# A change to a kernel

A Trainium2 kernel in raw Bass. Each change is traced through the code before it is run; then its result is given, and at the end why.

## The inputs

From the reference program:

~~~python
D_MODEL = 2048
BATCH = 1
SEQ = 256
DEPTH = 1
CHUNK = 64
Q_BLOCK = 128
N_MIXERS = 3
D_FF = 5632
FFN_RESIDUAL_WEIGHT = 0.5
RMS_EPS = 1e-6
A_HEADS = 8
A_QK_DIM = D_MODEL // (2 * A_HEADS)
A_V_DIM = D_MODEL // A_HEADS
A_IN = 2 * A_HEADS * A_QK_DIM + 2 * A_HEADS * A_V_DIM + 2 * A_HEADS
B_HEADS = 16
B_HEAD_DIM = D_MODEL // B_HEADS
B_IN = 3 * B_HEADS * B_HEAD_DIM + B_HEADS
C_HEADS = 4
C_K_DIM = D_MODEL // (2 * C_HEADS)
C_V_DIM = D_MODEL // C_HEADS
C_GATE_RANK = 16
C_GATE_TEMP = 16.0
C_IN = 2 * C_HEADS * C_K_DIM + 2 * C_HEADS * C_V_DIM + C_GATE_RANK
N_LAYERS_A = len(range(0, DEPTH, N_MIXERS))
N_LAYERS_B = len(range(1, DEPTH, N_MIXERS))
N_LAYERS_C = len(range(2, DEPTH, N_MIXERS))
kernel_name = "hybrid_mlstm_fox_gla_macaron_trunk"
_drawn_inputs = setup_inputs
def setup_inputs(seed: int = 0) -> dict:
    key = jax.random.key(seed)
    ks = jax.random.split(key, 24)
    f32 = jnp.float32
    nrm = lambda k, shape, fan_in: jax.random.normal(k, shape, f32) * (fan_in ** -0.5)
    gain = lambda k, shape: 1.0 + 0.02 * jax.random.normal(k, shape, f32)
    x = jax.random.normal(ks[0], (BATCH, SEQ, D_MODEL), f32)
    ffn_norm = gain(ks[1], (DEPTH, 2, D_MODEL))
    ffn_w_in = nrm(ks[2], (DEPTH, 2, D_MODEL, 2 * D_FF), D_MODEL)
    ffn_w_out = nrm(ks[3], (DEPTH, 2, D_FF, D_MODEL), D_FF)
    mix_norm = gain(ks[4], (DEPTH, D_MODEL))
    a_w_in = nrm(ks[5], (N_LAYERS_A, D_MODEL, A_IN), D_MODEL)
    a_b_if = jnp.concatenate([
        -2.0 + 0.1 * jax.random.normal(ks[6], (N_LAYERS_A, A_HEADS), f32),
        3.0 + 0.1 * jax.random.normal(ks[7], (N_LAYERS_A, A_HEADS), f32)], axis=-1)
    a_head_norm = gain(ks[8], (N_LAYERS_A, A_HEADS * A_V_DIM))
    a_w_out = nrm(ks[9], (N_LAYERS_A, A_HEADS * A_V_DIM, D_MODEL), A_HEADS * A_V_DIM)
    b_w_in = nrm(ks[10], (N_LAYERS_B, D_MODEL, B_IN), D_MODEL)
    b_b_f = 2.0 + 0.1 * jax.random.normal(ks[11], (N_LAYERS_B, B_HEADS), f32)
    b_w_out = nrm(ks[12], (N_LAYERS_B, B_HEADS * B_HEAD_DIM, D_MODEL), B_HEADS * B_HEAD_DIM)
    c_w_in = nrm(ks[13], (N_LAYERS_C, D_MODEL, C_IN), D_MODEL)
    c_w_alpha = nrm(ks[14], (N_LAYERS_C, C_GATE_RANK, C_HEADS * C_K_DIM), C_GATE_RANK)
    c_b_alpha = 0.1 * jax.random.normal(ks[15], (N_LAYERS_C, C_HEADS * C_K_DIM), f32)
    c_head_norm = gain(ks[16], (N_LAYERS_C, C_HEADS * C_V_DIM))
    c_w_out = nrm(ks[17], (N_LAYERS_C, C_HEADS * C_V_DIM, D_MODEL), C_HEADS * C_V_DIM)
    final_norm = gain(ks[18], (D_MODEL,))
    return {"x": x, "ffn_norm": ffn_norm, "ffn_w_in": ffn_w_in, "ffn_w_out": ffn_w_out,
            "mix_norm": mix_norm, "a_w_in": a_w_in, "a_b_if": a_b_if, "a_head_norm": a_head_norm,
            "a_w_out": a_w_out, "b_w_in": b_w_in, "b_b_f": b_b_f, "b_w_out": b_w_out,
            "c_w_in": c_w_in, "c_w_alpha": c_w_alpha, "c_b_alpha": c_b_alpha,
            "c_head_norm": c_head_norm, "c_w_out": c_w_out, "final_norm": final_norm}
def setup_inputs(seed=0):
    import zlib
    import numpy as np
    out = dict(_drawn_inputs(seed))
    spreads = {}
    factors = {'ffn_norm': 4.062, 'a_head_norm': 5.997, 'final_norm': 2.839}
    for name, (base, spread) in spreads.items():
        noise = np.random.default_rng([zlib.crc32(name.encode()), seed]).standard_normal(out[name].shape)
        drawn = base * np.exp(spread * noise) if base else spread * noise
        out[name] = __import__('jax').numpy.asarray(drawn.astype(out[name].dtype))
    for name, factor in factors.items():
        out[name] = (out[name] * factor).astype(out[name].dtype)
    return out
~~~

## The kernel

This version passes the check below. Parts that the changes do not touch are left out, as marked.

~~~python
from contextlib import ExitStack
import concourse.bass as bass
from concourse import mybir
F32 = mybir.dt.float32
F32R = mybir.dt.float32r
I32 = mybir.dt.int32
ALU = mybir.AluOpType
ACT = mybir.ActivationFunctionType
AXX = mybir.AxisListType.X
P = 128
F_AT = 32
COLS = 512
# ... lines 13 to 23 stand in the diff
                  a_w_out, final_norm, out):
    _, SEQ, D = x.shape
    FF = ffn_w_out.shape[2]
    HEADS = a_b_if.shape[1] // 2
    QK = D // (2 * HEADS)
    VD = D // HEADS
    TT = SEQ // P
    KD, KF = D // P, FF // P
    ND, NF = D // COLS, FF // COLS
    GD, GF = KD // GK, KF // GK
    NQ, NV = HEADS * QK // COLS, HEADS * VD // COLS
    K_SCALE = QK ** -0.5
    GKT = F_AT // HEADS
    assert TT == 2 and QK == P and VD == 2 * P and GD == 8 and GD % RING == 0 and 2 * GF % RING == 0
# ... lines 38 to 55 left out
    SILUS = (0, NF + NV)
    HALF_K = KD // 2
    GROUPS = NF - 1
    PAIR_UNITS = len(UNITS) * GROUPS
    PAIR_HALVES = 2 * ITEMS * GROUPS
# ... lines 61 to 64 left out
    def item(group, u):
        return ITEMS * group + FIRST_ITEM[u]
    def halves(i, n):
        return PAIR_HALVES * i + 2 * n
    def landings(i, n):
        return 16 * (i * len(range(n % SLOTS, PAIR_UNITS, SLOTS)) + n // SLOTS + 1)
    with ExitStack() as ctx:
        def sb(name, shape, dt=F32):
            return ctx.enter_context(nc.sbuf_tensor(name, shape, dt))
        def sem(name):
            return ctx.enter_context(nc.semaphore(name))
        h = sb("h", [P, TT, D])
        u_hi = sb("u_hi", [P, KD, SEQ], F32R)
        u_lo = sb("u_lo", [P, KD, SEQ], F32R)
        raw = sb("raw", [P, RING, GK, COLS])
        w_hi = sb("w_hi", [P, RING, GK, COLS], F32R)
        w_lo = sb("w_lo", [P, RING, GK, COLS], F32R)
# ... lines 82 to 89 stand in the diff
        newton = sb("newton", [P, 4, 2 * TT])
        rstd = sb("rstd", [P, 4, TT])
        with ExitStack() as mixer_place:
            def mx(name, shape, dt=F32):
                return mixer_place.enter_context(nc.sbuf_tensor(name, shape, dt))
            y_hi = mx("y_hi", [P, KD, SEQ], F32R)
            y_lo = mx("y_lo", [P, KD, SEQ], F32R)
# ... lines 97 to 99 left out
            heads_out = mx("heads_out", [P, TT, COLS])
# ... lines 101 to 111 left out
        with ExitStack() as pair_place:
            def pp(name, shape, dt=F32):
                return pair_place.enter_context(nc.sbuf_tensor(name, shape, dt))
            g32 = pp("g32", [P, KF, SEQ])
            mixed = pp("mixed", [P, 4, COLS])
            s_hi = pp("s_hi", [P, 4, SEVENS, P], F32R)
            s_lo = pp("s_lo", [P, 4, SEVENS, P], F32R)
            d_hi = pp("d_hi", [P, 2, PLAINS, P], F32R)
            d_lo = pp("d_lo", [P, 2, PLAINS, P], F32R)
            raw_more = pp("raw_more", [P, 4, COLS])
            w_hi_more = pp("w_hi_more", [P, 4, COLS], F32R)
            w_lo_more = pp("w_lo_more", [P, 4, COLS], F32R)
        with ExitStack() as side_place:
            def sp_(name, shape, dt=F32):
# ... lines 126 to 132 stand in the diff
            def hd(name, shape, dt=F32):
                return hidden_place.enter_context(nc.sbuf_tensor(name, shape, dt))
            g_lo = hd("g_lo", [P, KF, SEQ], F32R)
            g_hi = hd("g_hi", [P, KF, SEQ], F32R)
        GWS = 2 * KD * HEADS + P
        with ExitStack() as gate_place:
            def gp(name, shape, dt=F32):
                return gate_place.enter_context(nc.sbuf_tensor(name, shape, dt))
            gp("gate_pad", [P, 2 * KF, SEQ])
            gw = gp("gw", [P, GWS])
# ... lines 143 to 152 stand in the diff
        floor_t = sb("floor_t", [P, TT, HEADS])
        den = sb("den", [P, TT])
        den_inv = sb("den_inv", [P, TT])
        head_sq = sb("head_sq", [P, TT])
        head_newton = sb("head_newton", [P, 2 * TT])
        head_rstd = sb("head_rstd", [P, TT])
# ... lines 159 to 161 left out
        raw_slots = [blocks(raw, 0), blocks(raw, 1), raw_more[:, :, :]]
        hi_slots = [blocks(w_hi, 0), blocks(w_hi, 1), w_hi_more[:, :, :]]
        lo_slots = [blocks(w_lo, 0), blocks(w_lo, 1), w_lo_more[:, :, :]]
        acc = ctx.enter_context(nc.psum_tensor("acc", [P, 2 * TT, COLS], F32))
        aux = [ctx.enter_context(nc.psum_tensor(f"aux{i}", [P, COLS], F32)) for i in range(4)]
        bcast_ps, scores_ps, num_ps, turn_ps = aux
        den_ps = bcast_ps[:, SEQ:SEQ + TT]
        p2, p4, p6, p7 = (acc[:, n, :] for n in range(4))
        p5, p3, p1 = aux[0][:, :], aux[1][:, :], aux[2][:, :]
# ... lines 171 to 176 left out
        raw_landed = [sem(f"raw_landed{i}") for i in range(RING)]
        left_landed = [sem(f"left_landed{i}") for i in range(SLOTS)]
        right_landed = [sem(f"right_landed{i}") for i in range(SLOTS)]
        pair_high = sem("pair_high")
# ... lines 181 to 186 stand in the diff
        first_kept = sem("first_kept")
        right_summed = sem("right_summed")
        drained = sem("drained")
        hidden_turned = sem("hidden_turned")
# ... lines 191 to 196 left out
        granules_used = sem("granules_used")
# ... lines 198 to 203 left out
        silu_ready = sem("silu_ready")
# ... lines 205 to 207 left out
        gains_ready = sem("gains_ready")
# ... lines 209 to 233 left out
        w_in = [ffn_w_in[0, i].rearrange("(k p) n -> p k n", p=P) for i in range(2)]
# ... lines 235 to 243 left out
        def _(sp):
            def load(w, g, more, k0, col):
                if g >= RING:
                    sp.wait_ge(low_ready, g - RING + 1 + more)
# ... lines 248 to 254 left out
            def load_groups(i):
                for group in range(GROUPS):
                    for u, (kind, k) in enumerate(UNITS):
                        n = len(UNITS) * group + u
                        s = n % SLOTS
                        if n >= SLOTS:
                            pu = (u - SLOTS) % len(UNITS)
                            pg = (n - SLOTS) // len(UNITS)
                            sp.wait_ge(pair_low, halves(i, item(pg, pu) + 1))
# ... lines 264 to 267 left out
                        at = (group + 1) * COLS
# ... lines 269 to 275 left out
                        sp.dma_start(raw_slots[s][:, 2:4], right).then_inc(right_landed[s], 16)
            def load_out(i):
                for q in range(RING):
                    sp.wait_ge(pair_low, PAIR_HALVES * (i + 1) - RING + q + 1)
# ... lines 280 to 313 left out
        def _(pool):
# ... lines 315 to 317 left out
            nc.gpsimd.affine_select(out=ident[:, :], in_=ident[:, :], compare_op=ALU.not_equal, fill=1.0,
                                    base=0, pattern=[[-1, P]], channel_multiplier=1)\
                .then_inc(consts_ready, 1)
            pool.wait_ge(x_landed[ND - 1], 16)
# ... lines 322 to 327 stand in the diff
                k0, col = n // 2 * GKT, 2 * (NQ + NV) * COLS + n % 2 * HEADS
                pool.dma_start(gw[:, n * F_AT:(n + 1) * F_AT].rearrange("p (k h) -> p k h", h=HEADS),
                               mix_in[:, k0:k0 + GKT, col:col + HEADS]).then_inc(gw_landed, 16)
# ... lines 331 to 335 left out
            def keep(r, n):
                pool.wait_ge(tile_ready, r - R_HID1 + 1)
                nc.gpsimd.tensor_copy(h[:, :, n * COLS:(n + 1) * COLS], tile[:, :, :])\
# ... lines 339 to 341 left out
            for hd_ in range(HEADS):
                pool.wait_ge(decay_ready, hd_ + 1)
                for at in (0, 2 * P):
                    last = nc.gpsimd.affine_select(out=decay[:, at:at + P], in_=decay[:, at:at + P],
                                                   compare_op=ALU.is_ge, fill=0.0, base=0,
                                                   pattern=[[1, P]], channel_multiplier=-1)
# ... lines 348 to 353 stand in the diff
            pool.wait_ge(final_gain_landed, 16)
            for n in range(ND):
                cols = slice(n * COLS, (n + 1) * COLS)
                for t in range(TT):
                    if n == ND - 1:
                        pool.wait_ge(last_ready, t + 1)
                    elif t == 0:
                        pool.wait_ge(tile_ready, R_H3 + n - R_HID1 + 1)
                    last = nc.gpsimd.tensor_tensor(h[:, t, cols], tile[:, t, :], final_gain[:, cols],
# ... lines 363 to 366 left out
        def _(pe):
            def matmuls(c, ring, k, kk, t, granules, s_hi, s_lo):
                tok = slice(t * P, (t + 1) * P)
                for n, (s, w) in enumerate(((s_hi, w_hi), (s_hi, w_lo), (s_lo, w_hi))):
# ... lines 371 to 384 left out
            def turn(r, more, half, src=None, ps=None):
# ... lines 386 to 390 left out
                for kk in range(2):
                    for t in range(TT):
                        a, at = (2 * half + kk) * P, kk * SEQ + t * P
# ... lines 394 to 396 left out
            def chunk_turn(c, g, granules, s_hi, s_lo, r, gm=0, rm=0, wait_from=None):
# ... lines 398 to 403 left out
                else:
                    run(c, g, gm, 4, wait_from, granules, s_hi, s_lo)
                    pe.wait_ge(turned_low, 2 * turn_no(r) + 1 + 2 * rm)
                    run(c, g, gm, wait_from, wait_from + 1, granules, s_hi, s_lo)
                    pe.wait_ge(turned_low, 2 * turn_no(r) + 2 + 2 * rm)
                    run(c, g, gm, wait_from + 1, granules, granules, s_hi, s_lo)
            def turn_hidden(i, j, half):
                if half == 0:
                    pe.wait_ge(tile_ready, R_HID[i] + j - R_HID1 + 1)
                if i or j or half:
                    pe.wait_ge(hidden_kept, 2 * (NF * i + j) + half)
                for kk in range(2):
                    for t in range(TT):
                        a, at = (2 * half + kk) * P, kk * SEQ + t * P
                        mm = nc.tensor.transpose(turn_ps[:, at:at + P], tile[:, t, a:a + P], ident[:, :])
                mm.then_inc(hidden_turned, 1)
            def product(bank, side_hi, side_lo, wide_hi, wide_lo, start, stop):
                nc.tensor.matmul(bank, side_hi, wide_hi, start=start, stop=False)
                nc.tensor.matmul(bank, side_hi, wide_lo, start=False, stop=False)
                return nc.tensor.matmul(bank, side_lo, wide_hi, start=False, stop=stop)
            T0, T1 = slice(0, P), slice(P, SEQ)
# ... lines 425 to 477 stand in the diff
                pe.wait_ge(sides_low, 2 * i + 2)
                for group in range(GROUPS):
                    for u, (kind, k) in enumerate(UNITS):
                        if kind == "plain":
# ... lines 482 to 489 stand in the diff
                for b in range(BLOCKS):
                    pe.wait_ge(hidden_low, BLOCKS * i + b + 1)
                    run(c, g, 0, 2 * b, 2 * b + 2, GF, g_hi, g_lo)
                    if b < 2:
                        turn_hidden(i, NF - 1, b)
            def ffn_out_turned():
                ffn_out_first(0)
                pe.wait_ge(drained, DRAINS * GROUPS)
                for n in range(1, ND):
                    chunk_turn(C_FFN_OUT[0] + n, G_FFN_OUT[0] + n * GF, GF, g_hi, g_lo, R_H1 + n - 1)
            def ffn_out_last():
                c, g = C_FFN_OUT[1], G_FFN_OUT[1]
                ffn_out_first(1)
                for n in range(1, ND):
                    if n >= 2:
                        pe.wait_ge(tile_ready, R_H3 + n - 2 - R_HID1 + 1)
                    run(c + n, g + n * GF, 0, 0, GF if n < ND - 1 else GF - RING, GF, g_hi, g_lo)
# ... lines 507 to 526 left out
            pe.wait_ge(gains_ready, 1)
# ... lines 528 to 551 left out
            for k in range(KD):
                for n, (w, s) in enumerate(((gw_hi, u_hi), (gw_hi, u_lo), (gw_lo, u_hi))):
                    at = k // GKT * 2 * F_AT + k % GKT * HEADS
# ... lines 555 to 593 left out
            def head_sums(hd_):
                pe.wait_ge(weighted_ready, hd_ + 1)
                cols = slice(hd_ * VD, (hd_ + 1) * VD)
                for t, parts in ((0, ((0, 0),)), (1, ((P, 0), (2 * P, 1)))):
                    for n, (at, s) in enumerate(parts):
                        first, last = n == 0, n == len(parts) - 1
# ... lines 600 to 634 left out
        def _(act):
# ... lines 636 to 648 left out
            def high(r, half, dst, gain, ps=None):
                act.wait_ge(turned, 2 * turn_no(r) + half + 1)
                ps = turn_ps if ps is None else ps
                for kk in range(2):
                    last = nc.scalar.activation(dst[:, kk], ps[:, kk * SEQ:(kk + 1) * SEQ], ACT.Copy,
                                                scale=gains[:, gain + kk:gain + kk + 1])
# ... lines 655 to 658 left out
            def square(norm, n, r):
# ... lines 660 to 663 left out
                for t in range(TT):
                    if r == R_H3 + ND - 1:
                        act.wait_ge(last_ready, t + 1)
                    src = h[:, t, n * COLS:(n + 1) * COLS] if r is None else tile[:, t, :]
                    done = TT * (ND * norm + n) + t
                    if done:
                        act.wait_ge(squared, done)
                    nc.scalar.activation(scratch[:, :], src, ACT.Square,
                                         accum_out=squares[:, norm, t, n:n + 1]).then_inc(squared, 1)
            def silu_first(i):
# ... lines 674 to 677 left out
                for t in range(TT):
                    last = nc.scalar.activation(tile[:, t, :], acc[:, TT * (C_FFN[i] % 2) + t, :], ACT.Silu,
                                                scale=rstd[:, 2 * i, t:t + 1])
                last.then_inc(silu_ready, 1)
            def silu(i, group):
                act.wait_ge(drained, DRAINS * (GROUPS * i + group) + 3)
                for t in range(TT):
                    last = nc.scalar.activation(tile[:, t, :], tile[:, t, :], ACT.Silu,
                                                scale=rstd[:, 2 * i, t:t + 1])
                last.then_inc(silu_ready, 1)
            def free(i, n, half):
                if n >= SLOTS:
                    act.wait_ge(pair_used, halves(i, n - SLOTS) + half + 1)
                elif n < 2:
                    act.wait_ge(granules_used, G_FFN_OUT[i] - RING + 2 * n + half + 1)
                else:
                    act.wait_ge(sides_summed, 2 * i + 2)
            def high_plain(i, group, u, half):
                n, unit = item(group, u), len(UNITS) * group + u
                landed = right_landed if half else left_landed
                act.wait_ge(landed[unit % SLOTS], landings(i, unit))
                free(i, n, half)
                at = slice(2 * half, 2 * half + 2)
                nc.scalar.activation(hi_slots[n % SLOTS][:, at], raw_slots[unit % SLOTS][:, at], ACT.Copy)\
                    .then_inc(pair_high, 1)
            def high_straight(i, group, u):
                n, unit = item(group, u), len(UNITS) * group + u
                act.wait_ge(left_landed[unit % SLOTS], landings(i, unit))
                act.wait_ge(right_landed[unit % SLOTS], landings(i, unit))
# ... lines 707 to 718 stand in the diff
                k = 4 * j + 2 * half
# ... lines 720 to 726 stand in the diff
            def high_sides(i):
                act.wait_ge(sides_summed, 2 * i + 1)
                nc.scalar.activation(s_hi[:, :, :, :], s_sum[:, :, :, :], ACT.Copy).then_inc(sides_high, 1)
            def high_differences(i):
                act.wait_ge(sides_summed, 2 * i + 2)
                nc.scalar.activation(d_hi[:, :, :, :], d_sum[:, :, :, :], ACT.Copy).then_inc(sides_high, 1)
            def ffn_in(i):
# ... lines 734 to 737 left out
                split(g + GD, 3, 5)
                high_sides(i)
                split(g + GD, 5, 6)
# ... lines 741 to 783 stand in the diff
                high_hidden(i, 0)
                split_out(i, 0, 2)
                high_hidden(i, 1)
                split_out(i, 2, 3)
                silu(i, GROUPS - 1)
# ... lines 789 to 800 left out
                for n in range(1, ND):
# ... lines 802 to 804 left out
                    if i == 0:
# ... lines 806 to 810 left out
                        if n == 1:
                            act.wait_ge(patterns_ready, 1)
                            act.wait_ge(gw_landed, 16 * 2 * KD // GKT)
                            nc.scalar.activation(gw_hi[:, :], gw[:, :], ACT.Copy).then_inc(gw_high_ready, 1)
# ... lines 815 to 830 left out
            nc.scalar.activation(gains[:, 0:KD], acc[:, 0, 0:KD], ACT.Copy).then_inc(gains_ready, 1)
            act.wait_ge(gains_ready, 1)
# ... lines 833 to 842 left out
            nc.scalar.activation(gains[:, KD:], bcast_ps[:, 0:3 * KD], ACT.Copy).then_inc(gains_ready, 1)
            ffn_in(0)
            ffn_out(0)
            def store_qk(n, half):
                act.wait_ge(turned, 2 * turn_no(R_QK + n) + half + 1)
                dst, head = (q_t, 4 * n) if n < NQ else (k_t, 4 * (n - NQ))
                nc.scalar.activation(dst[:, head + 2 * half], turn_ps[:, 0:SEQ], ACT.Copy,
                                     scale=1.0 if n < NQ else K_SCALE).then_inc(turned_high, 1)
            first_chunk(G_MIX, 1, R_H1 + ND - 1, GAIN_MIX)
            for n in range(1, 5):
# ... lines 853 to 858 left out
                if n == 4:
                    act.wait_ge(stab_turned, 1)
                    for t in range(TT):
                        at = (2 * t + 1) * HEADS
                        last = nc.scalar.activation(floor_t[:, t, :], bcast_ps[:, at:at + HEADS], ACT.Exp,
                                                    scale=-1.0)
# ... lines 865 to 877 left out
            def store_v(n):
                g_end = G_MIX + (5 + n) * GD
                act.wait_ge(granules_used, g_end)
                for t in range(TT):
                    last = nc.scalar.activation(v[:, t, n * COLS:(n + 1) * COLS],
                                                acc[:, TT * ((C_MIX + 4 + n) % 2) + t, :], ACT.Copy,
                                                scale=rstd[:, 1, t:t + 1])
# ... lines 885 to 900 left out
            def sigmoid(p):
# ... lines 902 to 904 left out
                for t in range(TT):
                    last = nc.scalar.activation(tile[:, t, :], acc[:, TT * (c % 2) + t, :], ACT.Sigmoid,
                                                scale=rstd[:, 1, t:t + 1])
# ... lines 908 to 957 left out
        def _(dve):
# ... lines 959 to 975 left out
            def low(r, half, hi, lo, gain, ps=None):
                dve.wait_ge(turned_high, 2 * turn_no(r) + half + 1)
                ps = turn_ps if ps is None else ps
                for kk in range(2):
                    last = nc.vector.scalar_tensor_tensor(
# ... lines 981 to 987 left out
            def inverse_root(y, x_, half_):
# ... lines 989 to 993 left out
                for step in range(3):
                    for t in range(n):
                        last = nc.vector.scalar_tensor_tensor(
# ... lines 997 to 999 left out
                    last = nc.vector.scalar_tensor_tensor(out=y, in0=term, scalar=1.5, in1=y,
# ... lines 1001 to 1004 left out
            def rms(norm, t0=0, t1=TT):
                dve.wait_ge(squared, TT * ND * (norm + 1) - TT + t1)
                link(nc.vector.tensor_reduce(mean_sq[:, norm, t0:t1], squares[:, norm, t0:t1, :], AXX,
                                             ALU.add))
                link(nc.vector.tensor_scalar(mean_sq[:, norm, t0:t1], mean_sq[:, norm, t0:t1], 1.0 / D,
                                             EPS, ALU.mult, ALU.add))
                inverse_root(rstd[:, norm, t0:t1], mean_sq[:, norm, t0:t1], newton[:, norm, 2 * t0:2 * t1])\
                    .then_inc(rstd_ready, 1)
            def gate_first(i):
                dve.wait_ge(granules_used, G_FFN_OUT[i])
                dve.wait_ge(silu_ready, SILUS[i] + 1)
                for t in range(TT):
                    last = nc.vector.scalar_tensor_tensor(
# ... lines 1018 to 1020 left out
            def gate_hidden(i, group):
                dve.wait_ge(drained, DRAINS * (GROUPS * i + group) + 5)
                dve.wait_ge(silu_ready, SILUS[i] + group + 2)
                for t in range(TT):
                    last = nc.vector.scalar_tensor_tensor(
# ... lines 1026 to 1072 stand in the diff
            def drain_left(i, group):
                dve.wait_ge(pair_used, halves(i, item(group, 7)) + 1)
                dve.wait_ge(hidden_turned, 2 * (NF * i + group) + 2)
                dve.wait_ge(drained, DRAINS * (GROUPS * i + group) + 2)
                nc.vector.tensor_tensor(tile[:, :, :], acc[:, 0:2, :], sums[:, 0:2, :], ALU.add)\
                    .then_inc(drained, 1)
            def drain_right(i, group):
                dve.wait_ge(right_summed, GROUPS * i + group + 1)
                dve.wait_ge(drained, DRAINS * (GROUPS * i + group) + 3)
                nc.vector.tensor_tensor(sums[:, 1:3], aux[0][:, None, :].to_broadcast([P, 2, COLS]),
                                        sums[:, 1:3], ALU.add).then_inc(drained, 1)
            def drain_last(i, group):
                dve.wait_ge(pair_used, halves(i, item(group, 7)) + 2)
                dve.wait_ge(drained, DRAINS * (GROUPS * i + group) + 4)
                nc.vector.tensor_tensor(sums[:, 2], p3, sums[:, 2], ALU.add).then_inc(drained, 1)
# ... lines 1088 to 1100 left out
            def sum_differences():
                for b in range(2):
                    ks = slice(b * HALF_K + SEVENS, (b + 1) * HALF_K)
                    last = nc.vector.tensor_tensor(d_sum[:, b], u_all[:, ks, 0:P], u_all[:, ks, P:SEQ],
                                                   ALU.subtract)
                last.then_inc(sides_summed, 1)
            def low_sides(i):
                dve.wait_ge(sides_high, 2 * i + 1)
                nc.vector.tensor_tensor(s_lo[:, :, :, :], s_sum[:, :, :, :], s_hi[:, :, :, :].bitcast(F32),
                                        ALU.subtract).then_inc(sides_low, 1)
            def low_differences(i):
                dve.wait_ge(sides_high, 2 * i + 2)
                nc.vector.tensor_tensor(d_lo[:, :, :, :], d_sum[:, :, :, :], d_hi[:, :, :, :].bitcast(F32),
                                        ALU.subtract).then_inc(sides_low, 1)
            def add_residual(c, g_end, r, n, factor, norm):
# ... lines 1116 to 1122 left out
                elif norm > 1:
                    dve.wait_ge(kept, ND * (norm - 1))
                for t in range(TT):
                    last = nc.vector.scalar_tensor_tensor(
                        out=tile[:, t, :], in0=acc[:, TT * (c % 2) + t, :], scalar=factor,
                        in1=h[:, t, n * COLS:(n + 1) * COLS], op0=ALU.mult, op1=ALU.add)
                last.then_inc(tile_ready, 1)
            def ffn_in(i):
# ... lines 1131 to 1134 left out
                sum_differences()
                split(g + GD, 4, 5)
                low_sides(i)
                split(g + GD, 5, 6)
# ... lines 1139 to 1182 stand in the diff
                                        g_hi[:, 4 * b:4 * b + 4].bitcast(F32), ALU.subtract)\
                    .then_inc(hidden_low, 1)
            def ffn_out(i):
                c, g, r = C_FFN_OUT[i], G_FFN_OUT[i], R_HID[i] + NF - 1
                low_hidden(i, 0)
                split(g, 0, 2)
                drain_left(i, GROUPS - 1)
                low_hidden(i, 1)
                split(g, 2, 3)
                drain_right(i, GROUPS - 1)
                drain_last(i, GROUPS - 1)
                split(g, 3, 4)
                gate_hidden(i, GROUPS - 1)
# ... lines 1196 to 1198 left out
                for n in range(1, ND):
                    c, g, r = c + 1, g + GF, r + 1
                    split(g, 0, 3)
                    if i == 0:
# ... lines 1203 to 1208 left out
                        if n == 1:
                            dve.wait_ge(gw_high_ready, 1)
                            nc.vector.tensor_tensor(gw_lo[:, :], gw[:, :], gw_hi[:, :].bitcast(F32),
                                                    ALU.subtract).then_inc(gw_ready, 1)
# ... lines 1213 to 1224 left out
            dve.wait_ge(gains_ready, 1)
# ... lines 1226 to 1311 left out
            def head_divide(hd_):
                at = hd_ % 2 * VD
# ... lines 1314 to 1330 left out
            def head_norm(hd_):
                at = hd_ % 2 * VD
# ... lines 1333 to 1428 left out
~~~

## The check

Each version is built for the chip and then run in the instruction-level simulator with its race detector on. The run must end, and the outputs must be finite and agree with the reference within bounds. A version can fail by a data race, a semaphore race, a deadlock, NaN or inf, wrong values, a read of memory that it has not written, or a refusal by the build. The simulator fills memory that was never written with NaN and refuses most reads of bytes that still belong to an earlier tile.

## Change 1, to the kernel above

~~~diff
--- before.py
+++ after.py
@@ -13,11 +13,11 @@
 GK = 2
 RING = 4
 EPS = 1e-6
-UNITS = (("plain", 3), ("seven", 0), ("plain", 4), ("seven", 1), ("plain", 5), ("seven", 2),
-         ("plain", 6), ("plain", 7))
-SEVENS, PLAINS = 3, 5
-FIRST_ITEM = (0, 1, 3, 4, 6, 7, 9, 10)
-ITEMS = 11
+UNITS = (("seven", 0), ("plain", 4), ("seven", 1), ("plain", 5),
+         ("seven", 2), ("plain", 6), ("seven", 3), ("plain", 7))
+SEVENS, PLAINS = 4, 4
+FIRST_ITEM = (0, 2, 3, 5, 6, 8, 9, 11)
+ITEMS = 12
 SLOTS = 3
 DRAINS = 5
 def trunk_program(nc, x, ffn_norm, ffn_w_in, ffn_w_out, mix_norm, a_w_in, a_b_if, a_head_norm,
@@ -82,8 +82,6 @@
         tile = sb("tile", [P, TT, COLS])
         sums = sb("sums", [P, 3, COLS])
         ident = sb("ident", [P, P])
-        gain_rows = sb("gain_rows", [3 * KD, P])
-        first_rows = sb("first_rows", [KD, P])
         gains = sb("gains", [P, 4 * KD])
         squares = sb("squares", [P, 4, TT, ND])
         mean_sq = sb("mean_sq", [P, 4, TT])
@@ -126,7 +124,7 @@
                 return side_place.enter_context(nc.sbuf_tensor(name, shape, dt))
             sp_("side_pad", [P, KF, SEQ])
             d_sum = sp_("d_sum", [P, 2, PLAINS, P])
-            sp_("side_pad2", [P, 25 * SEQ])
+            sp_("side_pad2", [P, 28 * SEQ])
             u_all = sp_("u_all", [P, KD, SEQ])
             s_sum = sp_("s_sum", [P, 4, SEVENS, P])
         with ExitStack() as hidden_place:
@@ -143,10 +141,13 @@
             gw_hi = gp("gw_hi", [P, GWS], F32R)
             gw_lo = gp("gw_lo", [P, GWS], F32R)
             select = gp("select", [HEADS, HEADS, P], F32R)
+        with ExitStack() as row_place:
+            gain_rows = row_place.enter_context(nc.sbuf_tensor("gain_rows", [3 * KD, P], F32))
+            first_rows = row_place.enter_context(nc.sbuf_tensor("first_rows", [KD, P], F32))
         with ExitStack() as end_place:
             end_place.enter_context(nc.sbuf_tensor("end_pad", [P, 2 * KF, SEQ], F32))
             final_gain = end_place.enter_context(nc.sbuf_tensor("final_gain", [P, D], F32))
-        ctx.enter_context(nc.sbuf_tensor("place_fence", [P, 98, SEQ], F32))
+        ctx.enter_context(nc.sbuf_tensor("place_fence", [P, 100, SEQ], F32))
         gate_bias = sb("gate_bias", [HEADS, 2])
         ones = sb("ones", [P, 1])
         A_t = sb("A_t", [P, TT, HEADS])
@@ -181,6 +182,8 @@
         pair_low = sem("pair_low")
         pair_used = sem("pair_used")
         mixed_ready = sem("mixed_ready")
+        mixed_negated = sem("mixed_negated")
+        mixed_added = sem("mixed_added")
         sides_summed = sem("sides_summed")
         sides_high = sem("sides_high")
         sides_low = sem("sides_low")
@@ -322,6 +325,14 @@
             pool.dma_start(gate_bias[:, :], a_b_if[0].rearrange("(a h) -> h a", a=2),
                            allow_slow_non_contiguous=True)\
                 .then_inc(bias_landed, 16)
+            def add_weights(i):
+                for n in range(GROUPS * SEVENS):
+                    group, k = divmod(n, SEVENS)
+                    at = (group + 1) * COLS
+                    pool.wait_ge(mixed_negated, SEVENS * GROUPS * i + n + 1)
+                    pool.dma_start(mixed[:, 3], w_in[i][:, k + HALF_K, at:at + COLS], accum_op=ALU.add)\
+                        .then_inc(mixed_added, 16)
+            add_weights(0)
             pool.wait_ge(pair_used, PAIR_HALVES)
             nc.gpsimd.memset(gw[:, 2 * KD * HEADS:], 0.0).then_inc(patterns_ready, 1)
             for n in range(2 * KD // GKT):
@@ -348,6 +359,7 @@
                 last.then_inc(decay_masked, 1)
             for n in range(ND):
                 keep(R_H2 + n, n)
+            add_weights(1)
             pool.wait_ge(pair_used, 2 * PAIR_HALVES)
             pool.dma_start(final_gain[:, :], final_norm.partition_broadcast(P))\
                 .then_inc(final_gain_landed, 16)
@@ -425,53 +437,55 @@
             def plain_unit(i, group, u, k):
                 n = item(group, u)
                 hi, lo = hi_slots[n % SLOTS], lo_slots[n % SLOTS]
-                first, last = u == 0, u == len(UNITS) - 1
-                done = DRAINS * (GROUPS * i + group)
-                if first and group:
-                    pe.wait_ge(drained, done - 2)
-                elif first:
-                    pe.wait_ge(silu_ready, SILUS[i] + 1)
+                last = u == len(UNITS) - 1
                 pe.wait_ge(pair_low, halves(i, n) + 1)
                 for b, kk in enumerate((k, k + HALF_K)):
                     for bank, tok in ((p2, T0), (p4, T1)):
                         mm = product(bank, u_hi[:, kk, tok], u_lo[:, kk, tok], hi[:, b], lo[:, b],
-                                     first and b == 0, last and b == 1)
+                                     False, last and b == 1)
                 mm.then_inc(pair_used, 1)
-                if first and group:
-                    pe.wait_ge(drained, done)
-                elif first and i == 0:
-                    pe.wait_ge(gains_ready, 2)
                 pe.wait_ge(pair_low, halves(i, n) + 2)
                 for b, kk in enumerate((k, k + HALF_K)):
                     mm = product(p5, u_hi[:, kk, T1], u_lo[:, kk, T1], hi[:, 2 + b], lo[:, 2 + b],
-                                 first and b == 0, last and b == 1)
+                                 False, last and b == 1)
                 if last:
                     mm.then_inc(right_summed, 1)
                 for b in range(2):
                     mm = product(p3, d_hi[:, b, k - SEVENS], d_lo[:, b, k - SEVENS], hi[:, 2 + b],
-                                 lo[:, 2 + b], first and b == 0, last and b == 1)
+                                 lo[:, 2 + b], False, last and b == 1)
                 mm.then_inc(pair_used, 1)
             def seven_unit(i, group, u, k):
                 n = item(group, u)
                 hi, lo = hi_slots[n % SLOTS], lo_slots[n % SLOTS]
                 first, last = k == 0, k == SEVENS - 1
+                done = DRAINS * (GROUPS * i + group)
+                if first and group:
+                    pe.wait_ge(first_kept, GROUPS * i + group)
+                elif first:
+                    pe.wait_ge(silu_ready, SILUS[i] + 1)
                 pe.wait_ge(pair_low, halves(i, n) + 2)
                 product(p1, u_hi[:, k, T0], u_lo[:, k, T0], hi[:, 0], lo[:, 0], first, last)
+                if first and group:
+                    pe.wait_ge(drained, done - 2)
                 product(p2, u_hi[:, k + HALF_K, T0], u_lo[:, k + HALF_K, T0], hi[:, 1], lo[:, 1],
-                        False, False).then_inc(pair_used, 1)
-                product(p3, s_hi[:, 3, k], s_lo[:, 3, k], hi[:, 2], lo[:, 2], False, False)\
+                        first, False).then_inc(pair_used, 1)
+                if first and group:
+                    pe.wait_ge(drained, done)
+                elif first and i == 0:
+                    pe.wait_ge(gains_ready, 2)
+                product(p3, s_hi[:, 3, k], s_lo[:, 3, k], hi[:, 2], lo[:, 2], first, False)\
                     .then_inc(pair_used, 1)
                 hi, lo = hi_slots[(n + 1) % SLOTS], lo_slots[(n + 1) % SLOTS]
+                pe.wait_ge(pair_low, halves(i, n + 1) + 1)
+                product(p5, s_hi[:, 0, k], s_lo[:, 0, k], hi[:, 0], lo[:, 0], first, False)
                 if first and group == 0:
                     pe.wait_ge(tile_ready, R_HID[i] - R_HID1 + 1)
-                pe.wait_ge(pair_low, halves(i, n + 1) + 1)
-                product(p5, s_hi[:, 0, k], s_lo[:, 0, k], hi[:, 0], lo[:, 0], False, False)
-                product(p7, s_hi[:, 2, k], s_lo[:, 2, k], hi[:, 1], lo[:, 1], first, last)\
+                product(p7, s_hi[:, 2, k], s_lo[:, 2, k], hi[:, 1], lo[:, 1], first, last)
+                product(p6, s_hi[:, 1, k], s_lo[:, 1, k], hi[:, 2], lo[:, 2], first, last)\
                     .then_inc(pair_used, 1)
                 pe.wait_ge(pair_low, halves(i, n + 1) + 2)
-                product(p6, s_hi[:, 1, k], s_lo[:, 1, k], hi[:, 2], lo[:, 2], first, last)
                 product(p4, u_hi[:, k + HALF_K, T1], u_lo[:, k + HALF_K, T1], hi[:, 3], lo[:, 3],
-                        False, False).then_inc(pair_used, 1)
+                        first, False).then_inc(pair_used, 1)
             def ffn_in_rest(i):
                 c, g = C_FFN[i], G_FFN[i]
                 run(c + 1, g + GD, 0, 0, GD, GD, u_hi, u_lo)
@@ -482,8 +496,8 @@
                             plain_unit(i, group, u, k)
                         else:
                             seven_unit(i, group, u, k)
-                        if u == 1 or u == 2:
-                            turn_hidden(i, group, u - 1)
+                        if u == 1 or u == 3:
+                            turn_hidden(i, group, u // 2)
             def ffn_out_first(i):
                 c, g = C_FFN_OUT[i], G_FFN_OUT[i]
                 pe.wait_ge(drained, DRAINS * GROUPS * (i + 1) - 2)
@@ -707,12 +721,25 @@
                 free(i, n, 1)
                 nc.scalar.activation(hi_slots[n % SLOTS][:, 0:3], raw_slots[unit % SLOTS][:, 0:3], ACT.Copy)\
                     .then_inc(pair_high, 2)
-            def high_mixed(i, group, u, half):
+            def negate_mixed(i, group, u):
+                s = SEVENS * (GROUPS * i + group) + UNITS[u][1]
+                act.wait_ge(mixed_ready, 2 * s + 2)
+                if s:
+                    pg, pu = (group, u - 2) if u else (group - 1, 6)
+                    act.wait_ge(pair_low, halves(i, item(pg, pu) + 2))
+                nc.scalar.activation(mixed[:, 3], mixed[:, 2], ACT.Copy, scale=-1.0)\
+                    .then_inc(mixed_negated, 1)
+            def high_mixed(i, group, u):
                 n, s = item(group, u) + 1, SEVENS * (GROUPS * i + group) + UNITS[u][1]
-                act.wait_ge(mixed_ready, 3 * s + (3 if half else 1))
-                free(i, n, half)
-                at = slice(2 * half, 2 * half + 2)
-                nc.scalar.activation(hi_slots[n % SLOTS][:, at], mixed[:, at], ACT.Copy)\
+                act.wait_ge(mixed_ready, 2 * s + 2)
+                free(i, n, 0)
+                nc.scalar.activation(hi_slots[n % SLOTS][:, 0:3], mixed[:, 0:3], ACT.Copy)\
+                    .then_inc(pair_high, 1)
+            def high_added(i, group, u):
+                n, s = item(group, u) + 1, SEVENS * (GROUPS * i + group) + UNITS[u][1]
+                act.wait_ge(mixed_added, 16 * (s + 1))
+                free(i, n, 1)
+                nc.scalar.activation(hi_slots[n % SLOTS][:, 3], mixed[:, 3], ACT.Copy)\
                     .then_inc(pair_high, 1)
             def keep_hidden(i, j, half):
                 act.wait_ge(hidden_turned, 2 * (NF * i + j) + half + 1)
@@ -720,7 +747,7 @@
                 nc.scalar.activation(g32[:, k:k + 2], turn_ps[:, :].rearrange("p (k t) -> p k t", k=2),
                                      ACT.Copy).then_inc(hidden_kept, 1)
             def keep_first(i, group):
-                act.wait_ge(pair_used, halves(i, item(group, 5)) + 1)
+                act.wait_ge(pair_used, halves(i, item(group, 6)) + 1)
                 if group:
                     act.wait_ge(drained, DRAINS * (GROUPS * i + group - 1) + 3)
                 nc.scalar.activation(sums[:, 0, :], p1, ACT.Copy).then_inc(first_kept, 1)
@@ -741,43 +768,44 @@
                 high_differences(i)
                 split(g + GD, 6, 8)
                 for group in range(GROUPS):
-                    if group == 0:
-                        high_plain(i, group, 0, 0)
-                        high_plain(i, group, 0, 1)
-                    high_straight(i, group, 1)
-                    high_mixed(i, group, 1, 0)
+                    high_straight(i, group, 0)
+                    negate_mixed(i, group, 0)
+                    high_mixed(i, group, 0)
+                    high_added(i, group, 0)
                     if group:
                         silu(i, group - 1)
-                    high_mixed(i, group, 1, 1)
-                    high_plain(i, group, 2, 0)
-                    high_plain(i, group, 2, 1)
-                    high_straight(i, group, 3)
+                    high_plain(i, group, 1, 0)
+                    high_plain(i, group, 1, 1)
+                    high_straight(i, group, 2)
+                    negate_mixed(i, group, 2)
+                    high_mixed(i, group, 2)
+                    high_added(i, group, 2)
+                    high_plain(i, group, 3, 0)
                     keep_hidden(i, group, 0)
-                    high_mixed(i, group, 3, 0)
-                    high_mixed(i, group, 3, 1)
-                    high_plain(i, group, 4, 0)
-                    high_plain(i, group, 4, 1)
+                    high_plain(i, group, 3, 1)
+                    high_straight(i, group, 4)
+                    negate_mixed(i, group, 4)
+                    high_mixed(i, group, 4)
+                    high_added(i, group, 4)
+                    high_plain(i, group, 5, 0)
                     keep_hidden(i, group, 1)
-                    high_straight(i, group, 5)
-                    high_mixed(i, group, 5, 0)
-                    high_mixed(i, group, 5, 1)
-                    high_plain(i, group, 6, 0)
-                    high_plain(i, group, 6, 1)
-                    keep_first(i, group)
+                    high_plain(i, group, 5, 1)
+                    high_straight(i, group, 6)
+                    negate_mixed(i, group, 6)
+                    high_mixed(i, group, 6)
+                    high_added(i, group, 6)
                     high_plain(i, group, 7, 0)
                     high_plain(i, group, 7, 1)
-                    if group < GROUPS - 1:
-                        high_plain(i, group + 1, 0, 0)
-                        high_plain(i, group + 1, 0, 1)
+                    keep_first(i, group)
             def high_hidden(i, b):
                 act.wait_ge(hidden_kept, 2 * (NF * i + b) + 2)
-                act.wait_ge(pair_used, PAIR_HALVES * (i + 1) - (0 if b > 1 else 4))
+                act.wait_ge(pair_used, PAIR_HALVES * (i + 1) - (0 if b > 1 else 2))
                 nc.scalar.activation(g_hi[:, 4 * b:4 * b + 4], g32[:, 4 * b:4 * b + 4], ACT.Copy)\
                     .then_inc(hidden_high, 1)
             def split_out(i, first, last):
                 for q in range(first, last):
                     if q < RING:
-                        act.wait_ge(pair_used, PAIR_HALVES * (i + 1) - RING + q + 1)
+                        act.wait_ge(pair_used, halves(i, item(GROUPS - 1, 6)) + q + 1)
                     split(G_FFN_OUT[i], q, q + 1)
             def ffn_out(i):
                 g, r = G_FFN_OUT[i], R_HID[i] + NF - 1
@@ -1026,47 +1054,50 @@
                         out=tile[:, t, :], in0=sums[:, 2 - t, :], scalar=rstd[:, 2 * i, t:t + 1],
                         in1=tile[:, t, :], op0=ALU.mult, op1=ALU.mult)
                 last.then_inc(tile_ready, 1)
-            def low_plain(i, group, u, half):
+            def low_plain(i, group, u):
                 n, unit = item(group, u), len(UNITS) * group + u
-                dve.wait_ge(pair_high, halves(i, n) + half + 1)
-                at = slice(2 * half, 2 * half + 2)
-                nc.vector.tensor_tensor(lo_slots[n % SLOTS][:, at], raw_slots[unit % SLOTS][:, at],
-                                        hi_slots[n % SLOTS][:, at].bitcast(F32), ALU.subtract)\
-                    .then_inc(pair_low, 1)
+                for half in range(2):
+                    dve.wait_ge(pair_high, halves(i, n) + half + 1)
+                    at = slice(2 * half, 2 * half + 2)
+                    nc.vector.tensor_tensor(lo_slots[n % SLOTS][:, at], raw_slots[unit % SLOTS][:, at],
+                                            hi_slots[n % SLOTS][:, at].bitcast(F32), ALU.subtract)\
+                        .then_inc(pair_low, 1)
             def low_straight(i, group, u):
                 n, unit = item(group, u), len(UNITS) * group + u
                 dve.wait_ge(pair_high, halves(i, n) + 2)
                 nc.vector.tensor_tensor(lo_slots[n % SLOTS][:, 0:3], raw_slots[unit % SLOTS][:, 0:3],
                                         hi_slots[n % SLOTS][:, 0:3].bitcast(F32), ALU.subtract)\
                     .then_inc(pair_low, 2)
-            def low_mixed(i, group, u, half):
+            def low_mixed(i, group, u):
                 n = item(group, u) + 1
-                dve.wait_ge(pair_high, halves(i, n) + half + 1)
-                at = slice(2 * half, 2 * half + 2)
-                nc.vector.tensor_tensor(lo_slots[n % SLOTS][:, at], mixed[:, at],
-                                        hi_slots[n % SLOTS][:, at].bitcast(F32), ALU.subtract)\
+                dve.wait_ge(pair_high, halves(i, n) + 1)
+                nc.vector.tensor_tensor(lo_slots[n % SLOTS][:, 0:3], mixed[:, 0:3],
+                                        hi_slots[n % SLOTS][:, 0:3].bitcast(F32), ALU.subtract)\
+                    .then_inc(pair_low, 1)
+            def low_added(i, group, u):
+                n = item(group, u) + 1
+                dve.wait_ge(pair_high, halves(i, n) + 2)
+                nc.vector.tensor_tensor(lo_slots[n % SLOTS][:, 3], mixed[:, 3],
+                                        hi_slots[n % SLOTS][:, 3].bitcast(F32), ALU.subtract)\
                     .then_inc(pair_low, 1)
             def mix_weights(i, group, u):
                 unit, s = len(UNITS) * group + u, SEVENS * (GROUPS * i + group) + UNITS[u][1]
                 src = raw_slots[unit % SLOTS]
-                if group == 0 and UNITS[u][1] == 0:
+                if group == 0 and u == 0:
                     dve.wait_ge(sides_low, 2 * i + 2)
                 else:
-                    pg, pu = (group, u - 2) if UNITS[u][1] else (group - 1, 5)
+                    pg, pu = (group, u - 2) if u else (group - 1, 6)
                     dve.wait_ge(pair_low, halves(i, item(pg, pu) + 2))
                 dve.wait_ge(left_landed[unit % SLOTS], landings(i, unit))
                 dve.wait_ge(right_landed[unit % SLOTS], landings(i, unit))
                 nc.vector.tensor_tensor(mixed[:, 0:2], src[:, 0:3:2], src[:, 3:4].to_broadcast([P, 2, COLS]),
                                         ALU.subtract).then_inc(mixed_ready, 1)
-                dve.wait_ge(mixed_ready, 3 * s + 1)
+                dve.wait_ge(mixed_ready, 2 * s + 1)
                 nc.vector.tensor_tensor(mixed[:, 2], src[:, 2], mixed[:, 0], ALU.add).then_inc(mixed_ready, 1)
-                dve.wait_ge(mixed_ready, 3 * s + 2)
-                nc.vector.tensor_tensor(mixed[:, 3], src[:, 1], mixed[:, 2], ALU.subtract)\
-                    .then_inc(mixed_ready, 1)
             def drain_products(i, group):
                 done = DRAINS * (GROUPS * i + group)
                 dve.wait_ge(first_kept, GROUPS * i + group + 1)
-                dve.wait_ge(pair_used, halves(i, item(group, 5) + 2))
+                dve.wait_ge(pair_used, halves(i, item(group, 6) + 2) - 1)
                 nc.vector.tensor_tensor(sums[:, 2], p6, sums[:, 0], ALU.add).then_inc(drained, 1)
                 dve.wait_ge(drained, done + 1)
                 nc.vector.tensor_tensor(sums[:, 1], p7, sums[:, 2], ALU.add).then_inc(drained, 1)
@@ -1139,44 +1170,37 @@
                 low_differences(i)
                 split(g + GD, 6, 8)
                 for group in range(GROUPS):
-                    if group == 0:
-                        low_plain(i, group, 0, 0)
-                        low_plain(i, group, 0, 1)
-                    mix_weights(i, group, 1)
-                    low_straight(i, group, 1)
+                    mix_weights(i, group, 0)
+                    low_straight(i, group, 0)
                     if group:
+                        drain_products(i, group - 1)
+                        low_mixed(i, group, 0)
                         drain_left(i, group - 1)
-                        low_mixed(i, group, 1, 0)
                         drain_right(i, group - 1)
                         drain_last(i, group - 1)
-                        low_mixed(i, group, 1, 1)
+                        low_added(i, group, 0)
                         gate_hidden(i, group - 1)
                     else:
                         gate_first(i)
-                        low_mixed(i, group, 1, 0)
-                        low_mixed(i, group, 1, 1)
-                    low_plain(i, group, 2, 0)
-                    low_plain(i, group, 2, 1)
-                    mix_weights(i, group, 3)
-                    low_straight(i, group, 3)
-                    low_mixed(i, group, 3, 0)
-                    low_mixed(i, group, 3, 1)
-                    low_plain(i, group, 4, 0)
-                    low_plain(i, group, 4, 1)
-                    mix_weights(i, group, 5)
-                    low_straight(i, group, 5)
-                    low_mixed(i, group, 5, 0)
-                    low_mixed(i, group, 5, 1)
-                    low_plain(i, group, 6, 0)
-                    low_plain(i, group, 6, 1)
-                    low_plain(i, group, 7, 0)
-                    low_plain(i, group, 7, 1)
-                    if group < GROUPS - 1:
-                        low_plain(i, group + 1, 0, 0)
-                        drain_products(i, group)
-                        low_plain(i, group + 1, 0, 1)
-                    else:
-                        drain_products(i, group)
+                        low_mixed(i, group, 0)
+                        low_added(i, group, 0)
+                    low_plain(i, group, 1)
+                    mix_weights(i, group, 2)
+                    low_straight(i, group, 2)
+                    low_mixed(i, group, 2)
+                    low_added(i, group, 2)
+                    low_plain(i, group, 3)
+                    mix_weights(i, group, 4)
+                    low_straight(i, group, 4)
+                    low_mixed(i, group, 4)
+                    low_added(i, group, 4)
+                    low_plain(i, group, 5)
+                    mix_weights(i, group, 6)
+                    low_straight(i, group, 6)
+                    low_mixed(i, group, 6)
+                    low_added(i, group, 6)
+                    low_plain(i, group, 7)
+                drain_products(i, GROUPS - 1)
             def low_hidden(i, b):
                 dve.wait_ge(hidden_high, BLOCKS * i + b + 1)
                 nc.vector.tensor_tensor(g_lo[:, 4 * b:4 * b + 4], g32[:, 4 * b:4 * b + 4],
~~~

### Trace

1. Hunks in order.
 - Units reordered: sevens at u=0,2,4,6, plains at u=1,3,5,7; `ITEMS = 12`.
 - `gain_rows` and `first_rows` move into an overlaid place; `side_pad2` and `place_fence` grow.
 - New semaphores `mixed_negated` and `mixed_added`; Pool gets `add_weights`, an accumulating DMA into `mixed[:, 3]`.
 - PE: bank starts move from the plain unit to the first seven; the p7/p6 order and the place of `pair_used` change; turns follow u=1 and u=3.
 - ACT: `negate_mixed`, `high_mixed` on blocks 0:3, `high_added` on block 3; `keep_first`, `high_hidden` and `split_out` get new counts.
 - DVE: `low_mixed` and `low_added`, two `mixed_ready` increments per seven, `drain_products` moved.

2. Overlay bytes. g32 takes 45056, mixed 8192, s_hi and s_lo 16384, d_hi and d_lo 8192, and the three `*_more` buffers 24576: 102400 in all. The fence is 100 * 256 * 4 = 102400. On the side, 45056 + 4096 + 28672 + 16384 + 8192 = 102400. u_all begins at 77824, exactly at raw_more, and s_sum at 94208, exactly at w_lo_more. d_sum lies under mixed, whose first write waits for `sides_low` 2i+2. The layout holds.

3. Does `gain_rows` collide at offset 0? It lies under g32, first written by `keep_hidden` after the first hidden turn. The gain rows are consumed before `gains_ready` reaches 2, which ACT itself raises before `ffn_in(0)`. No conflict is visible; the row loads are left out.

4. Is the accumulated value right? DVE forms mixed2 = src2 + mixed0. ACT writes -mixed2, and the DMA adds row block k+HALF_K at column `at`. The old block was src1 - mixed2. PE uses src1 with `u_hi[:, k + HALF_K, T0]` into p2, a left product, so the row block agrees. The exact left column stands in omitted lines. The Trainium skill's DMA page allows accumulation from GpSimd only and warns that nothing holds the bytes between its read and its write. Here the negation precedes through `mixed_negated`, and the next write of block 3 waits for `pair_low` of the preceding mixed item, which follows `mixed_added` 16*(s+1). One DMA is in flight at a time, so full counts are unambiguous. For i=1 the thresholds start at 16*41, after 40 DMAs. That closes.

5. Can Pool block? `add_weights(0)` stands before `pair_used >= PAIR_HALVES`, and it feeds exactly those items. `add_weights(1)` follows the R_H2 keeps, which come from tiles earlier than `ffn_in(1)`'s groups. No cycle.

6. PE banks. In group 0, p2 starts after silu, p3 after the gains, p5 at item 1, and p7/p6 after `tile_ready`. In group 1, p1 waits for `first_kept` 1, p2 for `drained` 3, and p3 for `drained` 5. p5, p7, p6 and p4 come later on the same queue. Each bank's first product per group has start set, and later ones have it clear. p2, p3, p4 and p5 stop in the last plain. DVE's `drain_products` waits for halves(item 11)-1, item 10's first increment, by which p7 and p6 have finished. That closes.

7. Cross-group cycle? DVE at group 1 does mix, low_straight, drain_products(0), low_mixed, drain_left, drain_right and drain_last. These need group 0's items 10 and 11, already split. ACT's `high_mixed` at item 13 waits for item 10's first use. Silu(0) needs `drained` 3, which does not need silu. No deadlock.

8. Slot reuse for n >= 3. Twelve is a multiple of three, so item n-3 has the same kind as n. A mixed item's first `pair_used` now follows p5, p7 and p6, which read blocks 0, 1 and 2; the second follows block 3. So `high_mixed` writing 0:3 after the first half is sound at items 4, 58 and 118.

9. Slot reuse at item 1, the first trip. Is 0:3 free there too? `free(i, 1, 0)` takes `elif n < 2` and waits for
 `granules_used, G_FFN_OUT[i] - RING + 2 * n + half + 1`
 = G - 4 + 2 + 0 + 1 = G - 1. Slot 1 is `blocks(w_hi, 1)`: with four blocks per slot and GK = 2, blocks 0,1 are ring 2 and blocks 2,3 are ring 3. The wait proves ring 2 (granule G-2) used. Ring 3 holds granule G-1, the last granule of `run(c + 1, g + GD, ...)`, and needs count G. Yet the instruction writes `hi_slots[1][:, 0:3]`, so block 2 lands in ring 3's first block.

10. Does another wait order that write after PE's reads? Item 0's `free(i, 0, 1)` gives G - 2. `negate_mixed` and `high_mixed` wait for `mixed_ready` 2s+2. DVE's `mix_weights` behind it waits for `sides_low` 2i+2, then `left_landed` and `right_landed` of unit 0. Those loads refill raw storage, free once DVE has split it, not once PE has multiplied. `split(g + GD, 6, 8)` needs the new granules' slots, whose previous tenants are four granules older. DVE's `gate_first` does wait for `granules_used` at G, but it stands after `mix_weights` and `low_straight`, so ACT does not inherit it. Of the two writes into item 1's slot, it protects only the `w_lo` write.

11. The old split form wrote 0:2 under `free(..., 0)` and 2:4 under `free(..., 1)`, count G. The merge removed the second wait for block 2. ACT and PE are separate queues, which the Trainium skill's overview describes as independent processors tied only by semaphores. The write of `w_hi[:, 3, 0]` and the last granule's matmul reads are therefore unordered, at i=0 and again at i=1. If the write lands early, the values would be wrong as well.

12. Remaining counts. `high_hidden` b=0,1 covers exactly mixed's 8192 bytes and waits for all but two halves, past item 10. `split_out` starts at item 117, slot 0, and maps q=0..3 to its two halves and item 118's two. Both close.

13. Weighing. Values, banks, space and waits otherwise close. The item-1 write of block 2 under a count of G-1 has no closing line in the printed code. The forecast is a data race on `w_hi` ring 3 between ACT and PE, first met in `ffn_in(0)`.

Verdict before the run: it fails with a data race (chance of passing: 9 in 100).

### Result

The version failed with a data race.

~~~text
RaceCondition: Single-core race (core 0)
WRITE(w_hi) without proper synchronization with prior op READ(w_hi) which is PE instruction #220, but this WRITE is only synchronized with PE instructions through #214.
Prior Instruction I-1734 :  PE Matmult out=[dt.float32@acc_set+1536:[[2048, 128], [1, 512]]] in=[dt.float32r@w_hi_set+3072:[[4096, 128], [1, 512]], dt.float32r@u_lo_set+3712:[[4096, 128], [1, 128]]] start_tensor_calc=False stop_tensor_calc=False tile_size=(128, 128) tile_position=(0, 0) 
Current Instruction I-10514 : ACT Activation wait:S[granules_used]>=15 out=[dt.float32r@w_hi_set+2048:[[4096, 128], [1, 1536]]] in=[dt.float32@mixed_set:[[2048, 128], [1, 1536]], 0, 1, 0] func=ActivationFunctionType.Copy  update:S[pair_high]++1
~~~

## Trying a fix

Step 9 found it. The ACT write from offset 2048, 1536 long, is item 1's blocks 0:3 under `granules_used` >= 15; the PE read at 3072 is block 2, in granule G-1 with G = 16. Item 1 must wait for G, as `high_added` does.

~~~diff
--- before.py
+++ after.py
@@ -733,5 +733,5 @@
                 n, s = item(group, u) + 1, SEVENS * (GROUPS * i + group) + UNITS[u][1]
                 act.wait_ge(mixed_ready, 2 * s + 2)
-                free(i, n, 0)
+                free(i, n, 1 if n < 2 else 0)
                 nc.scalar.activation(hi_slots[n % SLOTS][:, 0:3], mixed[:, 0:3], ACT.Copy)\
                     .then_inc(pair_high, 1)
~~~

At item 1 of both passes the wait becomes G, so every ring 3 read precedes the write, and `low_mixed` inherits that order. Items from 4 on keep the first-half wait, which covers blocks 0:3. PE reaches G without item 1, and `high_added` asked for G already, so no cycle arises. The remaining risk is a second fault that the first one hid, such as in the accumulating DMA or in left-out lines. Chance of passing: 77 in 100.

The patched version passed the check.

The run confirms that count G at item 1 closes the reported race in the simulator; the patched version was not run on a chip. The patch cures the fault and keeps the three-block write. It gives up only the start of that write before granule G-1 is multiplied, which was never safe. No other mixed item lies below `SLOTS`, so no second place needs it.

## Why change 1 failed

A write into a slot must come after the last read of every ring place that it touches, through its own count or through another wait; the Trainium skill's architecture page says that engines synchronize only through semaphores. Before the change, item 1 was a straight item under `free(i, n, 1)`, count 16, and the first mixed item, 2, stood behind `sides_summed`. A chip could multiply overwritten weights too; how often is not run.

The trace in hindsight. The forecast was right, by the right cause. Step 9 decided it, and step 10 found no other ordering.

Step 11 is false in its history: "The old split form wrote 0:2 under `free(..., 0)` and 2:4 under `free(..., 1)`, count G". The first mixed item was then 1 + 1 = 2, and `free` sent both halves to `sides_summed` 2i + 2. Count G guarded item 1 through `high_straight`. So the reorder moved the first mixed item into slot 1, and the merge put its block 2 under the wait of the first half; neither alone makes this race.

Step 1 is also wrong in one detail: "the p7/p6 order" does not change. p7 comes before p6 in both versions; p6 only moved ahead of the first `pair_used` increment and of the second `pair_low` wait.

The patched version passing settles, for the simulator, the doubts of steps 2 to 8 and 12. Steps 3 and 4 rested partly on left-out lines. Step 9 and the fix also rest on `blocks` and `run`, whose lines are left out; the offsets in the message and the pass of the patched version agree with them.

To carry over. When a change reorders work items or widens a write, recompute the free count of each item, the first trip below the slot number included, and see that this count or another wait orders the write after the last read of every place that it touches.
